# A change to a kernel

A Trainium2 kernel in raw Bass. Each change is traced through the code before it is run; then its result is given, and at the end why.

## The inputs

From the reference program:

~~~python
D_MODEL = 1024
BATCH = 1
SEQ = 512
DEPTH = 2
DN_HEADS = 8
DN_HEAD_DIM = 128
DN_WIDTH = DN_HEADS * DN_HEAD_DIM
DN_CONV = 4
DN_CHUNK = 64
SWA_Q_HEADS = 16
SWA_KV_HEADS = 2
SWA_HEAD_DIM = 64
SWA_GROUP = SWA_Q_HEADS // SWA_KV_HEADS
SWA_WIDTH = SWA_Q_HEADS * SWA_HEAD_DIM
SWA_KV_WIDTH = SWA_KV_HEADS * SWA_HEAD_DIM
WINDOW = 128
SWA_BLOCK = 128
ROPE_THETA = 500000.0
ROPE_DIM = SWA_HEAD_DIM // 4
D_FF = 2816
FFN_CONV = 3
EPS = 1e-6
IN_SIZES = (3 * DN_WIDTH, DN_WIDTH, DN_HEADS, DN_HEADS, SWA_WIDTH, SWA_KV_WIDTH, SWA_KV_WIDTH, D_MODEL, D_MODEL)
IN_TOTAL = 4 * DN_WIDTH + 2 * DN_HEADS + SWA_WIDTH + 2 * SWA_KV_WIDTH + 2 * D_MODEL
DEPTH_2 = 1
CHUNK = 64
LEFT_CHUNKS = 8
BAND_CHUNKS = LEFT_CHUNKS + 1
BAND = BAND_CHUNKS * CHUNK
N_HEADS = 8
HEAD_DIM = 64
ATTN_WIDTH = N_HEADS * HEAD_DIM
MAX_REL = 128
N_REL = CHUNK + MAX_REL
ATTN_SCALE = 1.0 / math.sqrt(HEAD_DIM)
NEG_INF = -1e30
SSM_WIDTH = 512
SSM_GROUP = 16
SSM_GROUPS = SSM_WIDTH // SSM_GROUP
def setup_inputs(seed=0):
    out = dict(first_inputs(seed))
    for name, value in second_inputs(seed + 1).items():
        if name != "x":
            out[name + "_2"] = value
    return out
def setup_inputs(seed=0):
    import zlib
    import numpy as np
    out = dict(_drawn_inputs(seed))
    spreads = {}
    factors = {'norm_mix': 4.42,
     'dn_norm': 6.836,
     'swa_q_norm': 8.0,
     'swa_k_norm': 8.0,
     'swa_sinks': 4.686,
     'norm_ffn': 2.903,
     'ffn_conv_b': 4.975,
     'norm_gain_2': 8.0,
     'rel_bias_2': 8.0,
     'ssm_a_re_2': 64.0,
     'ssm_a_im_2': 64.0,
     'ssm_log_dt_2': 64.0,
     'ssm_b_re_2': 64.0,
     'ssm_b_im_2': 64.0,
     'ssm_c_re_2': 64.0,
     'ssm_c_im_2': 64.0,
     'b_glu_2': 60.488,
     'gate_bias_2': 45.395,
     'final_gain_2': 7.925}
    for name, (base, spread) in spreads.items():
        noise = np.random.default_rng([zlib.crc32(name.encode()), seed]).standard_normal(out[name].shape)
        drawn = base * np.exp(spread * noise) if base else spread * noise
        out[name] = __import__('jax').numpy.asarray(drawn.astype(out[name].dtype))
    for name, factor in factors.items():
        out[name] = (out[name] * factor).astype(out[name].dtype)
    return out
~~~

## The kernel

This version passes the check below. Parts that the changes do not touch are left out, as marked.

~~~python
import math
from contextlib import ExitStack
import numpy as np
import concourse.bass as bass
from concourse import mybir
F32 = mybir.dt.float32
F32R = mybir.dt.float32r
I32 = mybir.dt.int32
ALU = mybir.AluOpType
ACT = mybir.ActivationFunctionType
AX_X = mybir.AxisListType.X
ds = bass.ds
P = 128
D, T, DEPTH = 1024, 512, 2
KD, TT = D // P, T // P
# ... lines 16 to 41 left out
def constants():
# ... lines 43 to 74 left out
    parts["time"] = np.broadcast_to(np.arange(T // 8), (P, T // 8))
# ... lines 76 to 81 left out
TM, SW, QKV, SO, Z, DN, WO, UP, DOWN, SLABS = 0, 1, 6, 18, 22, 26, 30, 34, 56, 68
N_ADA, N_REST = 8, 16
G_TM, G_SW, G_QKV, G_SO, G_GB, G_GA, G_Z, G_DN, G_WO, G_UP, G_DOWN = 0, 2, 12, 36, 44, 52, 60, 68, 76, 84, 128
RING = 2
BANKS = 4
# ... lines 87 to 91 left out
def gemm_banks():
    bank, use, used = {}, {}, [0] * BANKS
    for gt in range(G_DOWN + 8):
        bank[gt] = gt % 3 if G_QKV <= gt < G_SO or G_GB <= gt < G_Z else gt % BANKS
        use[gt] = used[bank[gt]]
        used[bank[gt]] += 1
    return bank, use
def build(nc, d, out):
    _, where = constants()
    n_const = where[SECOND][0]
    with ExitStack() as ctx:
# ... lines 103 to 110 left out
        kd = sb("kd", [P, 2, P + T])
        vs = sb("vs", [P, TT + 1, P])
        cos_t, sin_t = sb("cos_t", [P, T]), sb("sin_t", [P, T])
        pv = sb("pv", [P, 3 * P])
        mod = sb("mod", [P, 48])
# ... lines 116 to 120 left out
        split = nc.alloc_sbuf_tensor_at("split", [P, 60, T], F32R, offset=at_arena)
        big = nc.alloc_sbuf_tensor_at("big", [P, 32, T], F32, offset=at_arena)
        sq = nc.alloc_sbuf_tensor_at("sq", [P, KD, T], F32, offset=at_arena + 32 * 4 * T)
        wk = nc.alloc_sbuf_tensor_at("wk", [P, 20, T], F32, offset=at_arena + 40 * 4 * T)
        after_arena = at_arena + 60 * 4 * T
# ... lines 126 to 132 stand in the diff
        def heads(ap):
            return ap.rearrange("p (h t) -> p h t", h=4)
# ... lines 135 to 142 left out
        def halves(pt, nk, w=P):
# ... lines 144 to 146 left out
        def products(early, landed, high_made, low_made, part_made, evacuated, bank, use):
            def make_high(act, n, e, pt, nk=KD, i=0, step=0, per=0):
# ... lines 149 to 153 left out
                if pt + per * i >= 2:
                    act.wait_ge(part_made, pt - 1 + i * per)
                nc.scalar.activation(halves(pt, nk)[0], slot(n, nk)[:, :, e * P:(e + 1) * P], ACT.Copy).then_inc(high_made, 1)
            def make_low(eng, on, n, e, pt, nk=KD, i=0, per=0):
                eng.wait_ge(high_made, pt + 1 + i * per)
                on.tensor_tensor(halves(pt, nk)[1], slot(n, nk)[:, :, e * P:(e + 1) * P], halves(pt, nk)[0], ALU.subtract
                                 ).then_inc(low_made, 1)
# ... lines 161 to 188 left out
            def gemm(pe, gt, rhs, nk=KD, i=0, per=0, weights=None, m=P, k0=0, k1=None, ready=None):
                k1 = nk if k1 is None else k1
                if k0 == 0:
                    pe.wait_ge(low_made, gt + 1 + i * per)
                    if use[gt] > 0:
                        pe.wait_ge(evacuated[bank[gt]], use[gt] + i * (per // BANKS))
                w_high, w_low = weights or halves(gt, nk)
# ... lines 196 to 202 left out
                if k1 == nk:
                    ins.then_inc(part_made, 1)
# ... lines 205 to 211 left out
        early = [[lasting(f"early{s}_{n}") for n in range(RING)] for s in range(DEPTH + 1)]
        ab_in = [lasting(f"ab_in{l}") for l in range(DEPTH)]
        kd_flat, vs_flat = kd[:, :, :].rearrange("p g t -> p (g t)"), vs[:, :, :].rearrange("p b c -> p (b c)")
        n_second = sum(n for a, n in where.values()) - n_const
        far = kd_flat[:, 1200:1208]
        VEC = 44
        A_RE, A_IM, LDT = (pv[:, VEC + 16 * n:VEC + 16 * n + 16] for n in range(3))
        rel_away = nc.dram_tensor("rel_away", (NH2, 384), F32, kind="Internal").ap()
        def const2(name):
            a, n = where[name]
            return kd_flat[:, a - n_const:a - n_const + n]
        with ExitStack() as st:
# ... lines 224 to 232 left out
            first_added, first_made = sem("first_added"), sem("first_made")
            rows_in, side_in, rows_turned, rows_copied, mod_made = (
                sem(s) for s in ("rows_in", "side_in", "rows_turned", "rows_copied", "mod_made"))
# ... lines 236 to 238 left out
            first_sum = kd_flat[:, 0:2 * T].rearrange("p (a c) -> p a c", a=2)
# ... lines 240 to 244 left out
            tm_high, tm_low = sem("tm_high"), sem("tm_low")
# ... lines 246 to 251 stand in the diff
                if h >= homes:
                    sp.wait_ge(first_added, 4 * (h - homes + 1))
                sp.dma_start(first_half(h, homes), cols(d["w_ada"], l, T * (h // 2), T, 4 * (h % 2), 4)
                             ).then_inc(first_in[h % homes], 16)
            def add_first(dve, h, homes):
                m, acc = h // 2, first_sum[:, h // 2 % 2, :]
                dve.wait_ge(first_in[h % homes], 16 * (h // homes + 1))
                for k in range(4 * (h % 2), 4 * (h % 2) + 4):
                    w = first_half(h, homes)[:, k % 4, :]
                    if k == 0:
                        if m >= 2:
                            dve.wait_ge(first_made, m - 1)
                        nc.vector.tensor_scalar(acc, w, c_act[:, 0:1], None, ALU.mult).then_inc(first_added, 1)
                    else:
                        dve.wait_ge(first_added, KD * m + k)
                        nc.vector.scalar_tensor_tensor(out=acc, in0=w, scalar=c_act[:, k:k + 1], in1=acc, op0=ALU.mult,
                                                       op1=ALU.add).then_inc(first_added, 1)
# ... lines 269 to 275 stand in the diff
                at = 0
                for name, n in (("b_ada", 48), ("norm_mix", KD), ("norm_ffn", KD), ("ffn_conv_b", FT), ("dn_norm", 1)):
# ... lines 278 to 297 left out
            def keep_rows(dve):
                dve.wait_ge(rows_turned, 1)
                for r, n in enumerate(n_rows):
                    ins = nc.vector.tensor_copy(pv[:, r * P:r * P + n], ps[6][:, r * P:r * P + n])
# ... lines 302 to 307 left out
                nc.gpsimd.tensor_tensor(tm_split[1], slot(TM)[:, :, 0:P], tm_split[0], ALU.subtract).then_inc(tm_low, 1)
            def make_gain(c):
# ... lines 310 to 315 stand in the diff
                nc.vector.tensor_tensor(mod[:, 0:2 * N_ADA], ps[5][:, 0:2 * N_ADA], pv[:, 0:2 * N_ADA], ALU.add
                                        ).then_inc(mod_made, 1)
                dve.wait_ge(mod_made, 1)
# ... lines 319 to 331 left out
            ada_added, ada_made = sem("ada_added"), sem("ada_made")
            high_made, low_made = sem("high_made"), sem("low_made")
            part_made = sem("part_made")
            evacuated = [sem(f"evacuated{b}") for b in range(BANKS)]
            tile_in, ada_in = [sem(f"tile_in{e}") for e in range(2)], [sem(f"ada_in{e}") for e in range(2)]
            bank, use = gemm_banks()
# ... lines 338 to 340 left out
            x_away = nc.dram_tensor("x_away", (P, KD, T), F32, kind="Internal").ap()
            gate_away = nc.dram_tensor("gate_away", (KD, P, T), F32, kind="Internal").ap()
# ... lines 343 to 346 left out
            ada_sum = vs_flat[:, 0:T].rearrange("p (a c) -> p a c", a=2)
            def quarter(n, k):
                return ring[:, n // 2, 1024 * (n % 2):1024 * (n % 2) + 1024].rearrange("p (k c) -> p k c", k=k)
            def ada_add(dve, m, k, w):
                acc = ada_sum[:, m % 2, :]
                if k == 0:
                    if m >= 2:
                        dve.wait_ge(ada_made, m - 1)
                    nc.vector.tensor_scalar(acc, w, c_act[:, 0:1], None, ALU.mult).then_inc(ada_added, 1)
                else:
                    dve.wait_ge(ada_added, KD * m + k)
                    nc.vector.scalar_tensor_tensor(out=acc, in0=w, scalar=c_act[:, k:k + 1], in1=acc, op0=ALU.mult,
                                                   op1=ALU.add).then_inc(ada_added, 1)
# ... lines 360 to 364 left out
            def ada_close(pe, m, out):
                pe.wait_ge(ada_added, KD * (m + 1))
# ... lines 367 to 370 left out
            def load_ada(sp, l, h):
                if h < 2:
                    sp.wait_ge(low_made, last_part(Z - 1))
                else:
                    sp.wait_ge(ada_added, 4 * (h - 1))
                sp.dma_start(quarter(2 + h % 2, 4), cols(d["w_ada"], l, 256 * (N_ADA + h // 2), 256, 4 * (h % 2), 4)
                             ).then_inc(ada_in[h % 2], 16)
            def load_tile(sp, l, t):
                sp.wait_ge(low_made, last_part(Z - 2) if t < 2 else G_GB + t - 1)
                c0 = (GB_COL if t < KD else GA_COL) + P * (t % KD)
                sp.dma_start(quarter(t % 2, KD), cols(d["w_in"], l, c0, P)).then_inc(tile_in[t % 2], 16)
            def load_slab(sp, l, n, i=0, step=0):
# ... lines 383 to 389 stand in the diff
                if n < SW + 4:
                    sp.dma_start(slot(n), cols(d["w_in"], l, SQ_COL + 256 * (n - SW), 256)).then_inc(s, 16)
# ... lines 392 to 407 left out
                elif n < DOWN:
                    pair, lin = (n - UP) // 2, (n - UP) % 2
                    sp.dma_start(slot(n), cols(d["w_up"], l, F * lin + 256 * pair + P * step * i, 256)).then_inc(s, 16)
                else:
                    pair, j = (n - DOWN) // 3, (n - DOWN) % 3
                    sp.dma_start(slot(n, DOWN_K[j]), cols(d["w_down"], l, 256 * pair + 512 * i, 256, sum(DOWN_K[:j]), DOWN_K[j])
# ... lines 414 to 420 left out
            def slab_of(gt):
                return SW + (gt - G_SW) // 2 if gt < G_GB else Z + (gt - G_Z) // 2
            def high(act, gt):
                if G_GB <= gt < G_Z:
                    t = gt - G_GB
                    act.wait_ge(tile_in[t % 2], 16 * (t // 2 + 1))
                    act.wait_ge(part_made, gt - 1)
                    nc.scalar.activation(halves(gt, KD)[0], quarter(t % 2, KD), ACT.Copy).then_inc(high_made, 1)
                else:
                    make_high(act, slab_of(gt), gt % 2, gt)
            def low(pool, gt):
                if G_GB <= gt < G_Z:
                    pool.wait_ge(high_made, gt + 1)
                    nc.gpsimd.tensor_tensor(halves(gt, KD)[1], quarter((gt - G_GB) % 2, KD), halves(gt, KD)[0], ALU.subtract
                                            ).then_inc(low_made, 1)
                else:
                    make_low(pool, nc.gpsimd, slab_of(gt), gt % 2, gt)
            rows2, dt_row, dt_wide = spare[0:76, 0, 0:P], spare[0:16, 1, 0:2], spare[0:16, 1, P:2 * P]
            rel_row, rel_wide = spare[0:NH2, 2, 0:N_REL], spare[0:NH2, 3, 0:384]
            c_raw, c_pad = [spare[:, 4, 256 * n:256 * n + 256] for n in range(2)], [spare[:, 5 + n, :] for n in range(2)]
# ... lines 441 to 443 left out
            def load_early_2(sp, n):
                sp.dma_start(slot(n), d["w_in_2"][0, :, 4 * AW + 256 * n:4 * AW + 256 * n + 256].rearrange("(k p) c -> p k c", p=P)
                             ).then_inc(early[DEPTH][n], 16)
            def load_rows_2(sp):
# ... lines 448 to 456 left out
                sp.dma_start(kd_flat[:, 0:n_second], d["consts"][:, n_const:n_const + n_second]).then_inc(const_in, 16)
# ... lines 458 to 600 left out
            for l in range(DEPTH):
# ... lines 602 to 614 left out
                with nc.Block() as block:
# ... lines 616 to 621 left out
                    def _(pe):
                        pe.wait_ge(low_made, 2)
                        for k in range(KD):
                            pe.wait_ge(mix_low, k + 1)
                            for e, (w_high, w_low) in enumerate((tm_split, ab_split)):
# ... lines 627 to 630 left out
                                if k == KD - 1:
                                    ins.then_inc(part_made, 1)
# ... lines 633 to 663 left out
                    def _(act):
# ... lines 665 to 678 left out
                        act.wait_ge(part_made, G_TM + 1)
                        nc.scalar.activation(v_tile, ps[G_TM][:, :], ACT.Copy).then_inc(evacuated[G_TM], 1)
                        act.wait_ge(part_made, G_TM + 2)
# ... lines 682 to 703 left out
                        for j in range(NSW):
# ... lines 705 to 709 left out
                            act.wait_ge(part_made, G_SW + j + 1)
# ... lines 711 to 716 left out
                    def _(dve):
                        for k in range(KD + 1):
# ... lines 719 to 721 left out
                            if k == 0:
                                dve.wait_ge(high_made, 2)
                                nc.vector.tensor_tensor(ab_split[1], ab_raw, ab_split[0], ALU.subtract).then_inc(low_made, 1)
# ... lines 725 to 771 left out
                    def _(pool):
                        nc.gpsimd.sem_inc(low_made, 1)
# ... lines 774 to 827 left out
                    def _(pe):
# ... lines 829 to 851 left out
                        def values(v):
                            i, w, nb = v // 4, v % 4, width(2 * v) // P
                            pe.wait_ge(a_tc, 2 * v + 2)
                            if v == 0:
                                pe.wait_ge(evacuated[3], use[G_SO + 3])
# ... lines 857 to 884 left out
                    def _(dve):
# ... lines 886 to 926 left out
                        def conv(t):
                            gt = G_QKV + t
                            y, tile = big[:, t, :], ps[bank[gt]]
                            dve.wait_ge(part_made, gt + 1)
                            w = [pv[:, P + 24 * tap + t:P + 24 * tap + t + 1] for tap in range(4)]
                            nc.vector.tensor_scalar(y, tile[:, :], w[3], None, ALU.mult).then_inc(c_tap, 1)
                            for s in (1, 2, 3):
                                dve.wait_ge(c_tap, 3 * t + s)
                                nc.vector.scalar_tensor_tensor(out=y[:, s:], in0=tile[:, 0:T - s], scalar=w[3 - s],
# ... lines 936 to 945 left out
                    def _(act):
# ... lines 947 to 972 left out
                        def silu(t):
                            gt = G_QKV + t
                            act.wait_ge(evacuated[bank[gt]], use[gt] + 1)
# ... lines 976 to 990 left out
                    def _(sp):
                        for n in range(SO + RING, Z):
# ... lines 993 to 999 stand in the diff
                        for t in range(2, KD + 2):
# ... lines 1001 to 1041 left out
                    def _(dve):
# ... lines 1043 to 1046 left out
                        for t in range(KD):
                            scale(2 * t)
                            dve.wait_ge(part_made, G_SO + t + 1)
# ... lines 1050 to 1062 left out
                    g_used, g_out, mod_step = sem("g_used"), [sem(f"g_out{e}") for e in range(2)], sem("mod_step")
                    NT, NP = 2 * KD, 2 * TT
# ... lines 1065 to 1092 left out
                    S = kd_flat[:, 0:2 * T].rearrange("p (h c) -> p h c", h=H)
# ... lines 1094 to 1105 left out
                    def _(sp):
                        def halves_by(t):
                            return min(2 * N_REST, 4 + 2 * t if t < 4 else 10 + 3 * max(0, t - 6))
# ... lines 1109 to 1115 stand in the diff
                    @block.gpsimd
                    def _(pool):
                        for t in range(2, NT + 2):
                            low(pool, G_GB + t)
                    @block.tensor
                    def _(pe):
                        done = 0
                        closed = 0
                        turned = 0
                        def close(m):
                            if m == 0:
                                pe.wait_ge(d_sdve, 2)
                            else:
                                pe.wait_ge(mod_step, m)
# ... lines 1130 to 1132 left out
                        def fill(n):
                            nonlocal done
                            for _ in range(n):
                                t, k = done // KD, done % KD
                                gemm(pe, G_GB + t, (hh, hl), k0=k, k1=k + 1)
# ... lines 1138 to 1144 stand in the diff
                        nc.tensor.matmul(ps[7][:, 0:32], const("upto"), decays, start=True, stop=True)
                        nc.tensor.matmul(ps[7][:, 32:64], ones, decays, start=True, stop=True).then_inc(d_cum, 1)
                        for p in range(NP):
# ... lines 1148 to 1172 left out
                            else:
                                pe.wait_ge(silu_made, QKV_TILES)
                                pe.wait_ge(evacuated[bank[G_SO + 7]], use[G_SO + 7] + 1)
# ... lines 1176 to 1223 left out
                        for c in range(TT):
                            for g in range(2):
# ... lines 1226 to 1239 left out
                                for n in range(4):
# ... lines 1241 to 1247 stand in the diff
                                    ins = nc.tensor.transpose(ps[7][:, n * P:(n + 1) * P], part(8, g, c)[:, n, :], ident)
# ... lines 1249 to 1272 left out
                        fill(NT * KD - done)
                        close_up_to(NT)
                    @block.scalar
                    def _(act):
                        done = 0
                        def served(t):
                            gt, side = G_GB + t, t // KD
                            act.wait_ge(part_made, gt + 1)
# ... lines 1281 to 1286 left out
                            if side:
                                act.wait_ge(evacuated[bank[gt]], use[gt] + 1)
# ... lines 1289 to 1388 left out
                        fill(NT * KD - done)
                    @block.vector
                    def _(dve):
                        done = added = open_ = 0
                        def served(t):
                            if t < KD:
                                gt = G_GB + t
                                dve.wait_ge(evacuated[bank[gt]], use[gt] + 1)
                                y = big[:, 24 + t, :]
                                nc.vector.tensor_tensor(y, y, gate(t), ALU.mult).then_inc(g_used, 1)
                        def opened(m):
                            dve.wait_ge(ada_made, m + 1)
                            a = 2 * (N_ADA + m)
                            nc.vector.tensor_tensor(mod[:, a:a + 2], ps[7][:, 64 + 2 * m:66 + 2 * m], pv[:, a:a + 2], ALU.add
                                                    ).then_inc(mod_step, 1)
                        def fill(n):
                            nonlocal done
                            for _ in range(n):
                                done += 1
                                if done % KD == 0:
# ... lines 1409 to 1420 stand in the diff
                            a, xx, xt, tmp = (b[g].rearrange("p (r c) -> p r c", c=SUB)
                                              for b in (sub_a, sub_x, sub_xt, sub_tmp))
# ... lines 1423 to 1524 left out
                                more(1)
# ... lines 1526 to 1532 stand in the diff
                    f_sum, m_high, m_low, gates_in, x_in_again = (
                        sem(s) for s in ("f_sum", "m_high", "m_low", "gates_in", "x_in_again"))
# ... lines 1535 to 1541 left out
                    def _(sp):
# ... lines 1543 to 1549 left out
                        if l + 1 < DEPTH:
                            sp.wait_ge(part_made, G_WO)
                            for h in range(2):
                                load_first(sp, l + 1, h, 2)
# ... lines 1554 to 1556 left out
                    def _(pool):
                        for gt in range(G_Z + 2, G_UP + 2):
                            low(pool, gt)
                    @block.tensor
                    def _(pe):
# ... lines 1562 to 1573 left out
                            sums(2 * t + 1)
                        for t in range(4, KD):
# ... lines 1576 to 1582 stand in the diff
                        nc.tensor.matmul(ps[7][:, :], ones, square_sum, start=True, stop=False)
                        pe.wait_ge(ffn_squared, KD)
                        nc.tensor.matmul(ps[7][:, :], ones, wk[:, 8 + (KD - 1) % 2, :], start=False, stop=True
                                         ).then_inc(ffn_summed, 2)
                        pe.wait_ge(low_made, G_UP + 2)
                        for e in range(2):
                            pe.wait_ge(evacuated[bank[G_UP + e]], use[G_UP + e])
                        for k in range(KD):
                            pe.wait_ge(ffn_low, k + 1)
                            for e in range(2):
                                w_high, w_low = halves(G_UP + e, KD)
                                for w, r in ((w_high, hh), (w_high, hl), (w_low, hh)):
                                    ins = nc.tensor.matmul(ps[bank[G_UP + e]][:, :], w[:, k, :], r[:, k, :],
                                                           start=(k == 0 and w is w_high and r is hh),
                                                           stop=(k == KD - 1 and w is w_low))
                                if k == KD - 1:
                                    ins.then_inc(part_made, 1)
                    @block.scalar
                    def _(act):
# ... lines 1602 to 1618 left out
                        def silu(t):
                            gt = G_Z + t
                            act.wait_ge(part_made, gt + 1)
# ... lines 1622 to 1664 left out
                    def _(dve):
# ... lines 1666 to 1670 left out
                        for t in range(KD + 1):
                            if t < KD:
                                dve.wait_ge(evacuated[bank[G_Z + t]], use[G_Z + t] + 1)
# ... lines 1674 to 1679 left out
                        for t in range(KD + 1):
                            if t < KD:
                                gt = G_DN + t
                                dve.wait_ge(part_made, gt + 1)
# ... lines 1684 to 1699 left out
                        for t in range(KD):
                            gt = G_WO + t
                            dve.wait_ge(part_made, gt + 1)
# ... lines 1703 to 1738 left out
                    def _(pe):
                        for t in range(2, 44):
                            gemm(pe, G_UP + t, (hh, hl))
                            if l + 1 < DEPTH and t in FIRST_CLOSED:
                                close_first(pe, FIRST_CLOSED.index(t))
                    @block.vector
                    def _(dve):
                        nc.vector.sem_inc(u_mult, 4)
                        def conv(j, i=0):
                            gt = up_a(j)
                            y, ps_ = wk[:, 4 + j % 4, :], ps[bank[gt]]
                            w = [pv[:, ds(2 * P + FT * tap + j + 4 * i, 1)] for tap in range(3)]
                            dve.wait_ge(part_made, gt + 1 + 8 * i)
                            dve.wait_ge(u_silu, j + 1 + 4 * i)
                            nc.vector.tensor_scalar(y, ps_[:, :], w[2], None, ALU.mult).then_inc(u_tap, 1)
                            for s in (1, 2):
                                dve.wait_ge(u_tap, 2 * j + s + 8 * i)
                                nc.vector.scalar_tensor_tensor(out=y[:, s:], in0=ps_[:, 0:T - s], scalar=w[2 - s],
                                                               in1=y[:, s:], op0=ALU.mult, op1=ALU.add
                                                               ).then_inc(u_tap if s < 2 else evacuated[bank[gt]], 1)
                        def times(j, i=0):
                            gt, g = up_a(j) + 2, wk[:, 8 + j % 4, :]
                            dve.wait_ge(u_silu, j + 5 + 4 * i)
                            dve.wait_ge(part_made, gt + 1 + 8 * i)
# ... lines 1763 to 1767 left out
                        for i in range(0, 5):
                            for j in (0, 2):
# ... lines 1770 to 1773 left out
                                if l + 1 < DEPTH and q < 7:
                                    for h in range(q + 1 if q else 0, q + 2):
                                        add_first(dve, h, 2)
# ... lines 1777 to 1780 left out
                    def _(act):
                        nc.scalar.sem_inc(u_silu, 4)
                        def silu(j, i=0):
                            gt = up_a(j)
                            act.wait_ge(evacuated[bank[gt]], use[gt] + 1 + 2 * i)
                            act.wait_ge(u_mult, j + 1 + 4 * i)
                            nc.scalar.activation(wk[:, 8 + j % 4, :], wk[:, 4 + j % 4, :], ACT.Silu,
                                                 bias=pv[:, ds(64 + j + 4 * i, 1)]).then_inc(u_silu, 1)
                        def high(j, i=0):
                            gt = up_a(j) + 2
                            if l + 1 < DEPTH and j + 4 * i == FIRST_HOME:
                                act.wait_ge(first_added, 4 * N_ADA)
                            act.wait_ge(evacuated[bank[gt]], use[gt] + 1 + 2 * i)
# ... lines 1794 to 1797 left out
                        stage_high(act, UP, 8, G_UP, work, rounds=5, started=True, ahead=UP + 20)
                        stage_high(act, UP + 20, 4, G_UP + 40, lambda t, i: (high if t >= 2 else silu)(20 + t % 2),
                                   started=True, ahead=DOWN)
                    def down_part(pair, j, e):
# ... lines 1802 to 1809 stand in the diff
                        else:
                            sp.wait_ge(part_made, G_UP + 44)
# ... lines 1812 to 1819 stand in the diff
                        for n in range(RING):
                            sp.wait_ge(low_made, last_part(SLABS - RING + n))
                            if l + 1 < DEPTH:
                                load_early(sp, l + 1, n)
                            else:
                                load_early_2(sp, n)
# ... lines 1826 to 1832 stand in the diff
                            act.wait_ge(mix_summed, k - 2)
                        act.wait_ge(evacuated[bank[gt]], use[gt] + 1 + k // 4)
                        nc.scalar.activation(mix_square(k) if k else mix_sum, x[:, k, :], ACT.Square).then_inc(mix_squared, 1)
                    def sum_down(dve, k):
# ... lines 1837 to 1839 left out
                        nc.vector.tensor_tensor(mix_sum, mix_sum, mix_square(k), ALU.add).then_inc(mix_summed, 1)
                    @block.scalar
                    def _(act):
                        def work(t, i):
                            if l + 1 < DEPTH and t == 11 and i == 1:
# ... lines 1845 to 1848 left out
                        stage_high(act, DOWN, 12, G_DOWN, work, nk=DOWN_K, rounds=2, started=True)
                        mix_rs_of(act)
                        if l + 1 < DEPTH:
                            act.wait_ge(side_in, 16 * 3)
                    @block.gpsimd
                    def _(pool):
                        stage_low(pool, nc.gpsimd, DOWN, 12, G_DOWN, nk=DOWN_K, rounds=2, started=True)
                        if l + 1 < DEPTH:
                            split_tm_low(pool)
                    @block.tensor
                    def _(pe):
                        for i in range(0, 2):
                            for pair in range(2):
                                for j, nk in enumerate(DOWN_K):
                                    k0 = sum(DOWN_K[:j])
                                    for e in range(2):
                                        pt, gt = down_part(pair, j, e), G_DOWN + 2 * pair + e
                                        pe.wait_ge(low_made, pt + 1 + 12 * i)
                                        if i == 0 and pair == 0 and e == 0:
                                            pe.wait_ge(u_mult, 4 + k0 + nk)
                                        if j == 0:
                                            pe.wait_ge(evacuated[bank[gt]], use[gt] + i)
                                        w_high, w_low = halves(pt, nk)
                                        for k in range(nk):
                                            for w, r in ((w_high, g_high), (w_high, g_low), (w_low, g_high)):
                                                ins = nc.tensor.matmul(ps[bank[gt]][:, :], w[:, k, :], r[:, k0 + k, :],
                                                                       start=(k0 + k == 0 and w is w_high and r is g_high),
# ... lines 1876 to 1881 stand in the diff
                                            else:
                                                turn_rows_2(pe)
                        pe.wait_ge(mix_summed, KD - 2)
                        nc.tensor.matmul(ps[7][:, :], ones, mix_sum, start=True, stop=False)
                        pe.wait_ge(mix_squared, KD)
                        nc.tensor.matmul(ps[7][:, :], ones, mix_square(KD - 1), start=False, stop=True).then_inc(mix_summed, 2)
                    @block.vector
# ... lines 1889 to 1894 stand in the diff
                                    if l + 1 < DEPTH:
                                        keep_rows(dve)
# ... lines 1897 to 1899 left out
                                for e in range(2):
                                    m, gt = 2 * pair + e, G_DOWN + 2 * pair + e
                                    dve.wait_ge(part_made, down_part(pair, 2, e) + 1 + 12 * i)
                                    xs = x[:, ds(4 * i + m, 1), :]
                                    nc.vector.scalar_tensor_tensor(out=xs, in0=ps[bank[gt]][:, :].unsqueeze(1),
                                                                   scalar=mod[:, ds(40 + 4 * i + m, 1)], in1=xs,
# ... lines 1906 to 1911 stand in the diff
            2 * n for n in (U2, Q2, K2, V2, ZA2, GA2, ZS2, GLU2, AO2, GS2, SO2, WO2, SLABS2))
        def gemm_banks_2():
            bank, use, used = {}, {}, [0] * BANKS
            for gt in range(TILES2):
                bank[gt] = gt % 3 if T_GA <= gt < T_GLU or gt >= T_WO else gt % BANKS
                use[gt] = used[bank[gt]]
                used[bank[gt]] += 1
            return bank, use, used
        with ExitStack() as st:
# ... lines 1921 to 1923 left out
            high_made, low_made, part_made = sem("high_made"), sem("low_made"), sem("part_made")
            evacuated = [sem(f"evacuated{b}") for b in range(BANKS)]
            bank, use, used = gemm_banks_2()
            make_high, make_low, stage_high, stage_low, gemm, by_token = products(
                early[DEPTH], landed, high_made, low_made, part_made, evacuated, bank, use)
# ... lines 1929 to 1934 left out
            def load_slab_2(sp, n):
                sp.wait_ge(low_made, 2 * (n - RING + 1))
# ... lines 1937 to 1946 left out
            def region(name, first, n, dt=F32):
                return nc.alloc_sbuf_tensor_at("b_" + name, [P, n, T], dt, offset=at_arena + first * 4 * T)
            def tile(a):
                return tiles[a][:, 0, :]
            def flat(name, first, n):
                whole = region(name, first, -(-n // T))
# ... lines 1953 to 1961 left out
            NCH = T // CH
# ... lines 1963 to 2039 left out
            with nc.Block() as block:
# ... lines 2041 to 2100 left out
                def _(pe):
                    pe.wait_ge(low_made, 2)
                    for k in range(KD):
                        pe.wait_ge(n_low, k + 1)
                        for gt in range(2):
# ... lines 2106 to 2110 left out
                            if k == KD - 1:
                                ins.then_inc(part_made, 1)
# ... lines 2113 to 2225 left out
                    for b in range(BANKS):
                        pe.wait_ge(evacuated[b], use[T_GA - BANKS + b] + 1)
# ... lines 2228 to 2273 left out
                def _(act):
# ... lines 2275 to 2288 left out
                    def keep(dst, gt, kind=ACT.Copy, done=None, **more):
                        act.wait_ge(part_made, gt + 1)
# ... lines 2291 to 2302 left out
                    for gt in range(T_GA):
                        high(act, gt + 2)
                        if gt < T_Q:
                            act.wait_ge(part_made, gt + 1)
# ... lines 2307 to 2431 left out
                def _(dve):
# ... lines 2433 to 2621 left out
                    for t in range(4):
                        mid = tile(glu_at[t])
                        gt = T_GLU + 4 + t
                        dve.wait_ge(evacuated[bank[gt]], use[gt] + 1)
# ... lines 2626 to 2632 left out
                    for m in range(KD):
                        gt = T_AO + m
                        dve.wait_ge(part_made, gt + 1)
# ... lines 2636 to 2639 left out
                    for m in range(KD + 1):
                        if m < KD:
                            gt = T_SO + m
                            dve.wait_ge(part_made, gt + 1)
# ... lines 2644 to 2650 left out
                    for t in range(KD):
                        gt = T_WO + t
                        dve.wait_ge(part_made, gt + 1)
# ... lines 2654 to 2669 left out
    table, _ = constants()
# ... lines 2671 to 2679 left out
~~~

## The check

Each version is built for the chip and then run in the instruction-level simulator with its race detector on. The run must end, and the outputs must be finite and agree with the reference within bounds. A version can fail by a data race, a semaphore race, a deadlock, NaN or inf, wrong values, a read of memory that it has not written, or a refusal by the build. The simulator fills memory that was never written with NaN and refuses most reads of bytes that still belong to an earlier tile.

## Change 1, to the kernel above

~~~diff
--- before.py
+++ after.py
@@ -126,7 +126,7 @@
         x = nc.alloc_sbuf_tensor_at("x", [P, KD, T], F32, offset=after_arena)
         hh, hl = (nc.alloc_sbuf_tensor_at(n, [P, KD, T], F32R, offset=after_arena + (8 + 8 * e) * 4 * T)
                   for e, n in enumerate(("hh", "hl")))
-        spare = nc.alloc_sbuf_tensor_at("spare", [P, KD, T], F32, offset=after_arena + 8 * 4 * T)
+        spare = nc.alloc_sbuf_tensor_at("spare", [P, 2 * KD, T], F32, offset=after_arena + 8 * 4 * T)
         SPLIT_SQ, SPLIT_WK, SPLIT_W = 32, 40, 52
         ps = [ctx.enter_context(nc.psum_tensor(f"ps{b}", [P, T], F32)) for b in range(8)]
         half_pi, eps = const("half_pi"), const("eps")
@@ -246,6 +246,8 @@
             def cols(w, l, c0, n, k0=0, k=KD):
                 return w[l, k0 * P:(k0 + k) * P, c0:c0 + n].rearrange("(k p) c -> p k c", p=P)
             def first_half(h, homes):
+                if h >= N_ADA:
+                    return spare[:, 4 * (h % homes):4 * (h % homes) + 4, :]
                 a = FIRST_HOME + 4 * (h % homes)
                 return big[:, a:a + 4, :]
             def load_first(sp, l, h, homes):
@@ -269,7 +271,7 @@
             def close_first(pe, m):
                 pe.wait_ge(first_added, KD * (m + 1))
                 for e in range(4):
-                    ins = nc.tensor.matmul(ps[5][:, 4 * m + e:4 * m + e + 1], first_sum[:, m % 2, e * P:(e + 1) * P],
+                    ins = nc.tensor.matmul(ps[5 if 2 * m < N_ADA else 4][:, 4 * m + e:4 * m + e + 1], first_sum[:, m % 2, e * P:(e + 1) * P],
                                            ones[:, 0:1], start=True, stop=True)
                 ins.then_inc(first_made, 1)
             def load_rows(sp, l):
@@ -310,6 +312,11 @@
                 nc.vector.scalar_tensor_tensor(out=gain[:, KD * c:KD * c + KD], in0=mod[:, 24 * c + KD:24 * c + 2 * KD],
                                                scalar=1.0, in1=pv[:, 48 + KD * c:48 + KD * c + KD],
                                                op0=ALU.add, op1=ALU.mult)
+            def rest_mod(dve):
+                dve.wait_ge(first_made, (N_ADA + N_REST) // 2)
+                dve.wait_ge(evacuated[bank[G_DOWN + 3]], use[G_DOWN + 3] + 2)
+                nc.vector.tensor_tensor(mod[:, 2 * N_ADA:48], ps[4][:, 2 * N_ADA:48], pv[:, 2 * N_ADA:48], ALU.add
+                                        ).then_inc(mod_made, 1)
             def first_mod(dve):
                 dve.wait_ge(rows_copied, 1)
                 dve.wait_ge(first_made, N_ADA // 2)
@@ -383,7 +390,10 @@
                 if step:
                     sp.wait_ge(low_made, last_part(n - RING + step) - 2 * step + i * 2 * step)
                 elif n == Z + 1:
-                    sp.wait_ge(ada_added, KD * N_REST)
+                    if l == 0:
+                        sp.wait_ge(ada_added, KD * N_REST)
+                    else:
+                        sp.wait_ge(low_made, G_GB + 2 * KD)
                 else:
                     sp.wait_ge(low_made, G_Z if n == Z else last_part(n - RING))
                 s = landed[n % RING]
@@ -993,7 +1003,7 @@
                             load_slab(sp, l, n)
                         for t in range(2):
                             load_tile(sp, l, t)
-                        for h in range(2):
+                        for h in range(2 if l == 0 else 0):
                             load_ada(sp, l, h)
                     @block.gpsimd
                     def _(pool):
@@ -1109,7 +1119,7 @@
                         for t in range(NT):
                             if t + 2 < NT:
                                 load_tile(sp, l, t + 2)
-                            for h in range(halves_by(t - 1) if t else 2, halves_by(t)):
+                            for h in range(halves_by(t - 1) if t else 2, halves_by(t)) if l == 0 else ():
                                 load_ada(sp, l, h)
                         for n in range(Z, Z + RING):
                             load_slab(sp, l, n)
@@ -1138,7 +1148,7 @@
                                 done += 1
                         def close_up_to(m):
                             nonlocal closed
-                            while closed < m:
+                            while closed < m and l == 0:
                                 close(closed)
                                 closed += 1
                         pe.wait_ge(n_rs, 4 * KD)
@@ -1241,7 +1251,8 @@
                                     nc.tensor.matmul(ps[5 + g][:, n * P:(n + 1) * P], S[:, 4 * g + n, :],
                                                      part(0, g, c)[:, n, :], start=(n == 0), stop=False)
                                 fill(1)
-                                pe.wait_ge(mod_step, closed)
+                                if closed:
+                                    pe.wait_ge(mod_step, closed)
                                 if turned:
                                     pe.wait_ge(d_kdec, turned)
                                 for n in range(4):
@@ -1409,12 +1420,12 @@
                                     served(done // KD - 1)
                         def more(n):
                             nonlocal added
-                            for _ in range(n):
+                            for _ in range(n if l == 0 else 0):
                                 ada_rest(dve, added // KD, added % KD)
                                 added += 1
                         def open_up_to(m):
                             nonlocal open_
-                            while open_ < m:
+                            while open_ < m and l == 0:
                                 opened(open_)
                                 open_ += 1
                         def invert(g):
@@ -1526,7 +1537,8 @@
                         fill(NT * KD - done)
                         more(NT * KD - added)
                         open_up_to(NT)
-                        dve.wait_ge(mod_step, NT)
+                        if l == 0:
+                            dve.wait_ge(mod_step, NT)
                         make_gain(1)
                     f_squared, f_summed, f_rs, f_scaled, f_silu, f_times, f_high, f_low = (
                         sem("f_" + s) for s in ("squared", "summed", "rs", "scaled", "silu", "times", "high", "low"))
@@ -1576,7 +1588,8 @@
                             gemm(pe, G_Z + t, (hh, hl))
                         for t in range(KD):
                             gemm(pe, G_DN + t, o_dn, ready=f_low if t == 0 else None)
-                        pe.wait_ge(mod_step, N_REST)
+                        if l == 0:
+                            pe.wait_ge(mod_step, N_REST)
                         for t in range(KD):
                             gemm(pe, G_WO + t, merged, ready=m_low if t == 0 else None)
                         pe.wait_ge(ffn_summed, KD - 2)
@@ -1802,8 +1815,15 @@
                         return G_DOWN + 6 * pair + 2 * j + e
                     @block.sync
                     def _(sp):
+                        def load_rest(*halves):
+                            for h in halves if l + 1 < DEPTH else ():
+                                load_first(sp, l + 1, h, 2)
+                        if l + 1 < DEPTH:
+                            sp.wait_ge(part_made, G_UP + 44)
+                        load_rest(8, 9)
                         for n in range(DOWN + RING, DOWN + 4):
                             load_slab(sp, l, n)
+                            load_rest(8 + n - DOWN)
                         if l + 1 < DEPTH:
                             sp.wait_ge(u_mult, 4 + FT)
                             load_rows(sp, l + 1)
@@ -1812,8 +1832,11 @@
                             load_rows_2(sp)
                         for n in range(DOWN + 4, DOWN + 6):
                             load_slab(sp, l, n)
+                            load_rest(8 + n - DOWN)
+                        load_rest(14)
                         for n in range(DOWN, DOWN + 6):
                             load_slab(sp, l, n, 1, 6)
+                            load_rest(*((15,), (16,), (17, 18), (19,), (20,), (21, 22, 23))[n - DOWN])
                         if l + 1 == DEPTH:
                             sp.wait_ge(rel_made, 3)
                             sp.dma_start(rel_away, rel_wide).then_inc(rel_out, 16)
@@ -1826,7 +1849,7 @@
                         if l + 1 == DEPTH:
                             sp.wait_ge(far_in, 16)
                             sp.wait_ge(rel_out, 16)
-                    mix_sum = kd_flat[:, 0:T] if l + 1 < DEPTH else wk[:, 10, :]
+                    mix_sum = spare[:, KD, :] if l + 1 < DEPTH else wk[:, 10, :]
                     def square_down(act, k):
                         gt = G_DOWN + k % 4
                         if k >= 3:
@@ -1876,6 +1899,9 @@
                                                                        stop=(k0 + k == FT - 1 and w is w_low))
                                         ins.then_inc(part_made, 1)
                                         k = 4 * i + 2 * pair
+                                        if l + 1 < DEPTH and j == 2 and e == 0:
+                                            for m in (4 + k, 5 + k):
+                                                close_first(pe, m)
                                         if j == 1 and e == 1 and k == 4:
                                             if l + 1 < DEPTH:
                                                 turn_rows(pe)
@@ -1889,6 +1915,8 @@
                     def _(dve):
                         for i in range(0, 2):
                             for pair in range(2):
+                                for h in range(8 + 4 * (2 * i + pair), 12 + 4 * (2 * i + pair)) if l + 1 < DEPTH else ():
+                                    add_first(dve, h, 2)
                                 if i == 0 and pair == 1 and l + 1 == DEPTH:
                                     prepare_2(dve)
                                 if i == 1 and pair == 1:
@@ -1906,6 +1934,8 @@
                                                                    op0=ALU.mult, op1=ALU.add).then_inc(evacuated[bank[gt]], 1)
                                     if 4 * i + m >= 2:
                                         sum_down(dve, 4 * i + m - 1)
+                        if l + 1 < DEPTH:
+                            rest_mod(dve)
                 clear_all()
         U2, Q2, K2, V2, ZA2, GA2, ZS2, GLU2, AO2, GS2, SO2, WO2, SLABS2 = 0, 2, 4, 6, 8, 10, 14, 16, 20, 24, 28, 32, 36
         T_U, T_Q, T_K, T_V, T_ZA, T_GA, T_ZS, T_GLU, T_AO, T_GS, T_SO, T_WO, TILES2 = (
~~~

### Trace

1. Hunks in order.
- `spare` grows from KD to 2*KD tiles, over `hh` and `hl`.
- `first_half` sends h >= 8 to `spare[:, 0:4]` or `[:, 4:8]`.
- `close_first` sends m >= 4 to `ps[4]`.
- `rest_mod` is new: it reads `ps[4]` and `pv`, writes `mod[:, 16:48]`, and increments `mod_made`.
- In `load_slab`, n == Z+1 waits on `low_made` when l is 1.
- In layer 1, `load_ada`, the `close`/`more`/`opened` work and the `mod_step` waits are skipped.
- The down block of layer 0 gains `load_rest` on SP, closes on PE, and `add_first` plus `rest_mod` on DVE.
- `mix_sum` moves from `kd_flat[:, 0:T]` to `spare[:, 8, :]`.

2. Space and bounds. `hh` starts at after_arena + 8 tiles and `hl` at + 16. The new `spare` covers tiles 8 to 23, exactly those two, so SBUF does not grow. The largest index used is tile 8. The last load, h=23, takes columns 512*11 = 5632 to 6143 of 6144. In bounds.

3. Does a DMA into `spare` meet a reader of `hh`? The UP matmuls read `(hh, hl)` and end at `part_made` G_UP+44. SP waits `sp.wait_ge(part_made, G_UP + 44)` before h=8. The down matmuls read `g_high` and `g_low`. The high-part code ties a `g_high` write at j + 4*i == FIRST_HOME to the old `big` homes, which places `g_high` in the arena. `mix_sum` in `hl` tile 0 is written by ACT only after a down evacuation, itself after all UP tiles. `rows2` and the other second-program views of `spare` belong to l+1 == DEPTH, when `load_rest` does nothing. Closed.

4. Where does `load_rows(sp, l + 1)` write? That line is left out. Its guard is `u_mult` 4+FT, while the branch whose target is `spare` uses `part_made`. The printed lines show no overlap.

5. Home reuse. `load_first` waits `first_added >= 4 * (h - homes + 1)`: h=8 waits 28, h=9 waits 32, h=10 waits 36 (half 8 added), h=23 waits 88 (half 21 added). From h=10 on, each is the half that last used that home. `first_in[h % 2]` for h=8 is awaited at 80, its fifth load; h=6 has been consumed before h=8 is issued, so two loads never share the semaphore in flight. At h=23 the wait is 192, the twelfth load. Closed.

6. Accumulator reuse. `first_sum[:, m % 2]` at m=6 waits `first_made >= 5`, meaning m=4 is closed; m=11 waits 10, meaning m=9 is closed. Each close waits 8*(m+1): 40 for m=4, 96 for m=11. Successive DVE steps wait on `first_added`, so the read-after-write has its semaphore, as the Trainium skill's vector page requires. The former `mix_sum` in `kd_flat[:, 0:T]` would have collided with `first_sum`, but it has moved. `mix_square` is left out; two T-wide homes beside the former `mix_sum` would need 1536 columns, and `kd_flat` has 1280.

7. Does the first trip deadlock? DVE adds halves 8 to 11 before evacuating pair 0. PE closes m=4 and 5 after part 4 and needs half 11. SP issues 8, 9, slab 58, 10, slab 59, 11. Slab 59 needs the low parts of slab 57 (parts 2, 3), which do not need the close. Part 7's high waits for tile 5, after the close, and slab 61 waits for part 7; half 11 was issued before slab 61. Closed.

8. Middle trip, i=0, pair=1. Half 14 waits 52, which is half 12 added after the pair 0 evacuation; slabs 56 to 58 are already loaded. The closes of m=6 and 7 need half 15. It follows slab 56 of round 1, which needs the low parts of slab 60 (parts 8, 9), before the close at part 10. Slab 58 of round 1 needs part 13, whose high needs tile 11, after the close; half 15 was issued earlier. Closed.

9. Round 1. Half 18 waits 68, half 16 added after the evacuation of (0,1), whose slabs are loaded. The closes of m=8 and 9 need half 19, issued after slab 59, which needs only slab 57's parts. Half 22 waits 84, half 20 added after the evacuation of (1,0). That evacuation needs slabs 56 to 58 and half 19, all issued. The closes of 10 and 11 need half 23; it waits for half 21, issued just before. No cycle.

10. PSUM. Down tiles use banks 0 to 3, `turn_rows` reaches `ps[6]`, the mix sums use `ps[7]`, and `first_mod` reads `ps[5]`. The new closes write `ps[4][:, 16:48]`, m=4 to 11 giving columns 16 to 47, all written before `rest_mod` reads them. `rest_mod` waits `first_made` 12, so PE has finished with bank 4. Each close matmul has start and stop set, so a cleared bit in the bank loses no data; the PSUM page of the Trainium skill says only bits are cleared. No printed down-block line uses `ps[4]` otherwise. Closed on these lines.

11. `rest_mod` overwrites `mod[:, 40:48]`, the scalars of the down evacuations. It waits `evacuated[bank[G_DOWN + 3]] >= use + 2`, the increment from i=1, pair=1, e=1, the last evacuation. `pv[:, 16:48]` comes from `keep_rows`, earlier on the same DVE queue; `first_mod` carries the `rows_copied` wait, though its call here is left out. If `first_mod` sits beside `keep_rows`, its `mod_made >= 1` is met only by its own increment, since `rest_mod` follows it. Chunk mapping: close m, e gives column 4m+e from weight column 128*(4m+e). The older path put chunk 16+2m at the same `mod` column. Values match.

12. Layer 1, slab Z+1. The new wait is `low_made` G_GB+16 = 60 = G_Z. It covers the last reader of ring slot 1, slab Z-1, and no ada quarter lands there. `ada_added` has no remaining printed wait in layer 1. `make_gain(1)` reads `mod` written in a former block. `pe.wait_ge(mod_step, N_REST)` ordered the DVE reads of `ps[7]`; layer 1 has none of those reads.

13. Removed with `close(0)` is `pe.wait_ge(d_sdve, 2)`, and `mod_step` no longer orders the first transpose into `ps[7]` behind DVE's reads of the decay sums. Could that transpose now race? It follows all NP pair steps and the `S` and `part(0, g, c)` products, whose inputs appear to derive from those decays; later transposes wait `d_kdec` at `turned`. The deciding waits are left out, so this stays the open point.

14. Weighing. Loads, adds, closes and evacuations trace without a cycle, the homes are guarded, and bank 4 is free. The riskiest new access is the DMA into `spare` over `hh`, closed by `sp.wait_ge(part_made, G_UP + 44)`. The residual risk is the dropped ordering on `ps[7]` in layer 1, or an unseen user of `kd_flat`, either of which would be a data race. The forecast is a pass.

Verdict before the run: it passes the check (chance of passing: 72 in 100).

### Result

The version passed the check. It also gave the right result on a Trainium2 chip.

## Why change 1 passed

A near version failed with a data race:

~~~text
RaceCondition: Single-core race (core 0)
WRITE(mod) without proper synchronization with prior op READ(mod) which is DVE instruction #1241, but this WRITE is only synchronized with DVE instructions through #1240.
[cut]
~~~

From that version to this one:

~~~diff
--- before.py
+++ after.py
@@ -315,4 +315,5 @@
             def rest_mod(dve):
                 dve.wait_ge(first_made, (N_ADA + N_REST) // 2)
+                dve.wait_ge(evacuated[bank[G_DOWN + 3]], use[G_DOWN + 3] + 2)
                 nc.vector.tensor_tensor(mod[:, 2 * N_ADA:48], ps[4][:, 2 * N_ADA:48], pv[:, 2 * N_ADA:48], ALU.add
                                         ).then_inc(mod_made, 1)
~~~

The easiest place to break is `rest_mod`. It writes `mod[:, 2 * N_ADA:48]`, columns 16 to 47, at the end of the down block of layer 0. The evacuations there still read `scalar=mod[:, ds(40 + 4 * i + m, 1)]`: columns 40 to 47, the last at i = 1, m = 3. All of this is on DVE.

`first_made` reaching 12 proves that PE has made the new columns. It says nothing of that last read. The added `dve.wait_ge(evacuated[bank[G_DOWN + 3]], use[G_DOWN + 3] + 2)` does: G_DOWN + 3 is 131, so bank 3, which is evacuated once per round. The second increment comes from the instruction that reads column 47.

The near version lacks only this line. Its message names a WRITE of `mod` against a READ by DVE instruction #1241, synchronized only through #1240. That read is likely the last evacuation. The deciding rule comes from the message: being on the same DVE queue does not order a write behind an earlier read; a wait or an explicit drain must. The Trainium skill's vector page measures stale same-engine read-after-write; harm on a chip from the near version is not run.

The freed homes, the accumulators and bank 4 are held by the `part_made`, `first_added` and `first_made` waits.

The trace in hindsight. The forecast was right. Step 11 decided it: it names the overwrite of `mod[:, 40:48]` and the wait for "the last evacuation", which is the line the near version lacks.

Step 4 rested on the left-out `load_rows`, step 6 partly on the left-out `mix_square`, step 11 on the unseen place of the `first_mod` call, and step 13 on left-out waits. The pass, in the simulator and on the chip, settles step 13's doubt about `ps[7]` in layer 1 and the unseen users of `kd_flat` for this version: no race was reported.

To carry over. When a change makes an engine overwrite a table whose entries served as scalar operands of its own earlier instructions in the same Block, find a wait that cannot be met before the last such reader is complete, or put an explicit drain between. A wait on the producer of the new values need not cover those reads.
